# A change to a kernel

A Trainium2 kernel in raw Bass. Each change is traced through the code before it is run; then its result is given, and at the end why.

## The inputs

From the reference program:

~~~python
D_MODEL = 1024
BATCH = 1
SEQ = 512
DEPTH = 1
CHUNK = 64
D_RNN = 1024
RNN_BLOCKS = 16
RNN_BLOCK_DIM = D_RNN // RNN_BLOCKS
CONV_WIDTH = 4
LRU_C = 8.0
N_HEADS = 16
N_KV_HEADS = 4
HEAD_DIM = 64
D_ATTN = N_HEADS * HEAD_DIM
D_KV = N_KV_HEADS * HEAD_DIM
IDX_HEADS = 8
IDX_DIM = 64
TOPK_MAX = 256
D_FF = 4 * D_MODEL
N_BRANCHES = 2
EPS = 1e-6
SPLITS = (D_RNN, D_RNN, D_ATTN, D_KV, D_KV, IDX_HEADS * IDX_DIM, IDX_DIM, IDX_HEADS, N_BRANCHES * D_MODEL)
D_IN = D_RNN + D_RNN + D_ATTN + D_KV + D_KV + IDX_HEADS * IDX_DIM + IDX_DIM + IDX_HEADS + N_BRANCHES * D_MODEL
MEM_LEN = 256
GLA_HEADS = 4
GLA_DK = 64
GLA_DV = 128
GLA_RANK = 16
GLA_TAU = 16.0
GLA_CHUNK = 64
SWA_HEADS = 8
SWA_KV_HEADS = 2
SWA_DH = 64
WINDOW = 128
REL_BUCKETS = 32
REL_MAX_DIST = 128
CROSS_HEADS = 4
CROSS_DH = D_MODEL // CROSS_HEADS
D_FF_2 = 2816
CONV_WIDTH_2 = 3
GLA_KW = GLA_HEADS * GLA_DK
GLA_VW = GLA_HEADS * GLA_DV
SWA_QW = SWA_HEADS * SWA_DH
SWA_KVW = SWA_KV_HEADS * SWA_DH
def setup_inputs(seed=0):
    out = dict(first_inputs(seed))
    for name, value in second_inputs(seed + 1).items():
        if name != "x":
            out[name + "_2"] = value
    return out
def setup_inputs(seed=0):
    import zlib
    import numpy as np
    out = dict(_drawn_inputs(seed))
    spreads = {}
    factors = {'norm1_w': 3.591,
     'rg_ba': 8.0,
     'rg_bx': 8.0,
     'q_norm_w': 8.0,
     'k_norm_w': 8.0,
     'idx_k_norm_w': 6.307,
     'gate_b': 8.0,
     'norm2_w': 2.814,
     'norm_mix_2': 4.761,
     'b_alpha_2': 3.636,
     'gla_gain_2': 8.0,
     'sinks_2': 45.048,
     'norm_cross_2': 8.0,
     'norm_mem_2': 8.0,
     'norm_ffn_2': 15.76,
     'conv_b_2': 32.405,
     'norm_final_2': 8.076}
    for name, (base, spread) in spreads.items():
        noise = np.random.default_rng([zlib.crc32(name.encode()), seed]).standard_normal(out[name].shape)
        drawn = base * np.exp(spread * noise) if base else spread * noise
        out[name] = __import__('jax').numpy.asarray(drawn.astype(out[name].dtype))
    for name, factor in factors.items():
        out[name] = (out[name] * factor).astype(out[name].dtype)
    return out
~~~

## The kernel

This version passes the check below. Parts that the changes do not touch are left out, as marked.

~~~python
from contextlib import ExitStack
import numpy as np
import concourse.bass as bass
from concourse import mybir
F32 = mybir.dt.float32
F32R = mybir.dt.float32r
BF16 = mybir.dt.bfloat16
I32 = mybir.dt.int32
ALU = mybir.AluOpType
ACT = mybir.ActivationFunctionType
AX = mybir.AxisListType.X
ds = bass.ds
P = 128
T = 512
D = 1024
KT = D // P
QT = T // P
# ... lines 18 to 21 left out
J_IK = 0
J_IQ = 1
J_K = 5
J_Q = 7
J_RNN = 15
# ... lines 27 to 49 left out
UNSEEN = -2.0e38
TAKEN = -3.0e38
# ... lines 52 to 54 left out
MASKED = -1.0e30
# ... lines 56 to 61 left out
    def did(self, ins):
        ins.then_inc(self.sem, 1)
        self.n += 1
# ... lines 65 to 74 left out
def build(nc, w_all, x_t, mem_t, vecs, consts, rg_w, consts2, row_table, out):
    with ExitStack() as ctx:
        def sb(name, shape, dt=F32):
            return ctx.enter_context(nc.sbuf_tensor(name, shape, dt))
        def sem(name):
            return ctx.enter_context(nc.semaphore(name))
# ... lines 81 to 83 left out
        a_hi = sb("a_hi", [P, KT, T], F32R)
        a_lo = sb("a_lo", [P, KT, T], F32R)
# ... lines 86 to 91 left out
        masked = cst[:, P + 64:2 * P]
        halves = cst[:, 2 * P:2 * P + 2]
        ones2 = cst[:, 2 * P + 2:2 * P + 4]
        flip = cst[:, 2 * P + 4:3 * P + 4]
        in_chunk = cst[:, 3 * P + 4:4 * P + 4]
        eps, eps64 = cst[:, 4 * P + 4:4 * P + 5], cst[:, 4 * P + 5:4 * P + 6]
        rq = sb("rq", [P, QT, 16])
        small = sb("small", [P, 144])
        sq = sb("sq", [P, 2, T])
        acc = sb("acc", [P, T])
        rstd = sb("rstd", [P, T])
        rcol = sb("rcol", [P, QT, 8])
        arena = sb("arena", [P, 38, T])
        x = arena[:, 30:38, :]
        def tiles(i, n=1):
            return arena[:, i:i + n, :]
        def flat(ap):
            return ap.rearrange("p a b -> p (a b)")
        p1 = tiles(0, 17)
        score = tiles(17, 3)
# ... lines 112 to 119 stand in the diff
        prob_t = tiles(34, 4)
        v_raw = tiles(34, 2)
        mix = tiles(0, 8)
        gate = arena[:, 19, :]
        sg1 = tiles(20, 8)
        act_t = tiles(0, 2)
# ... lines 126 to 128 left out
        rg = [arena[:, 0, :], arena[:, 1, :]]
        rc = [arena[:, 2, :], arena[:, 3, :]]
        rr = [arena[:, 4, :], arena[:, 5, :]]
        ri = [arena[:, 6, :], arena[:, 7, :]]
        ra = [arena[:, 17, :], arena[:, 18, :]]
        rt = [arena[:, 8, :], arena[:, 19, :]]
# ... lines 135 to 169 left out
        o_out = tiles(8, 8)
        job_ps = [ctx.enter_context(nc.psum_tensor(f"job{i}", [P, T], F32)) for i in range(2)]
        s_ps = [ctx.enter_context(nc.psum_tensor(f"score{i}", [P, T], F32)) for i in range(3)]
        t_ps = [ctx.enter_context(nc.psum_tensor(f"turn{i}", [P, T], F32)) for i in range(2)]
        o_ps = ctx.enter_context(nc.psum_tensor("o", [P, T], F32))
# ... lines 175 to 180 left out
        sums = o_ps[:, 0:P].rearrange("p (t c) -> p t c", c=32)
# ... lines 182 to 185 left out
        def s(name):
            if name not in SEMS:
                SEMS[name] = sem(name)
            return SEMS[name]
        def vcol(name, i=0, n=1):
            if isinstance(i, int):
                return vec[:, VEC[name] + i:VEC[name] + i + n]
            return vec[:, ds(i + VEC[name], n)]
        def at(t, i):
            return t[:, i, :] if isinstance(i, int) else flat(t[:, ds(i, 1), :])
        block = ctx.enter_context(nc.Block())
        @block.sync
        def _(sp):
            for sl in range(SLOTS):
                if sl >= 1:
                    sp.wait_ge(x_landed[sl], 16)
                sp.dma_start(raw[:, sl], w_all[sl]).then_inc(raw_landed[sl], 16)
            with sp.Fori(1, J_END // SLOTS) as i:
                for sl in range(SLOTS):
# ... lines 205 to 210 stand in the diff
                for sl in range(SLOTS):
                    pool.wait_ge(s("hi_ready"), i * SLOTS + (sl + 1))
                    for piece in range(PIECES):
                        c = slice(piece * KT * P // PIECES, (piece + 1) * KT * P // PIECES)
                        nc.gpsimd.tensor_tensor(w_lo[:, sl, c], raw[:, sl, c], w_hi[:, sl, c].bitcast(F32),
# ... lines 216 to 218 left out
        iw = small[:, 64:96].rearrange("p (t h) -> p t h", h=8)
        top8 = small[:, 96:120]
        nmax, rsum, rinv = small[:, 120:124], small[:, 124:128], small[:, 128:132]
        kqn = small[:, 132:133]
        g_dec = small[:, 0:16].rearrange("p (a n) -> p a n", n=8)
        g_end = small[:, 16:32].rearrange("p (a n) -> p a n", n=8)
        w_max = [small[:, 32 + 4 * i:36 + 4 * i] for i in range(2)]
        w_sum = [small[:, 40 + 4 * i:44 + 4 * i] for i in range(2)]
# ... lines 227 to 232 stand in the diff
            def block_of(k, kts, hi, lo, n=T, last=7, pieces=False):
                sl, ps = k % SLOTS, bank(k)
                for kt in kts:
                    if pieces and kt % (KT // PIECES) == 0:
                        pe.wait_ge(s("lo_ready"), k * PIECES + kt * PIECES // KT + 1)
                    c = slice(kt * P, kt * P + P)
                    mm(ps[:, 0:n], w_hi[:, sl, c], hi[:, kt, 0:n], start=kt == 0, stop=False)
                    mm(ps[:, 0:n], w_hi[:, sl, c], lo[:, kt, 0:n], start=False, stop=False)
                    ins = mm(ps[:, 0:n], w_lo[:, sl, c], hi[:, kt, 0:n], start=False, stop=kt == last)
                return ins
            def early(k, m):
                return isinstance(m, int) and k + 4 * m < J_RNN
            def open_job(k, m=0):
                if not early(k, m):
                    pe.wait_ge(s("lo_ready"), m * (4 * PIECES) + (k + 1) * PIECES)
                if not (isinstance(m, int) and k + 4 * m < 5):
                    pe.wait_ge(s("job_taken"), 4 * m + (k - 1) if k > 6 else 2)
            def job(k, hi, lo, m=0, n=T, last=7, tiles_ready=None):
                open_job(k, m)
                if tiles_ready is None:
                    block_of(k, range(last + 1), hi, lo, n, last, early(k, m)).then_inc(s("job_done"), 1)
                    return
                counts, base = tiles_ready
                for kt in range(last + 1):
                    pe.wait_ge(counts, base + kt + 1)
                    ins = block_of(k, [kt], hi, lo, n, last, early(k, m))
                ins.then_inc(s("job_done"), 1)
# ... lines 260 to 263 left out
            def norm_sum(n):
                pe.wait_ge(s("acc_done"), 8 * n + 8)
                sum_stat(acc, 20, ones2).then_inc(s("norm_sum"), 1)
            def spread(ps, col, tokens=QT, rows=slice(0, P)):
                for t in range(tokens):
                    ins = mm(ps[rows, t * P:t * P + P],
                             rcol[:, t, col:col + 1].to_broadcast([P, rows.stop - rows.start]),
                             ident, start=True, stop=True)
                return ins
            def norm_job(n, k, hi, lo, width=T, tokens=QT):
                open_job(k)
                block_of(k, range(0, 5), hi, lo, width, 7, early(k, 0))
                pe.wait_ge(s("norm_inv"), n)
                spread(t_ps[0], 0, tokens).then_inc(s("norm_spread"), 1)
# ... lines 278 to 287 stand in the diff
                ins = tp(t_ps[1][:, t * P:t * P + P], p1[:, 0, t * P:t * P + P], ident)
            ins.then_inc(s("iw_turned"), 1)
            job(J_IQ + 3, a_hi, a_lo)
            pe.wait_ge(s("qk_inv"), 1)
            pe.wait_ge(s("rstd_ready"), 1)
# ... lines 293 to 318 stand in the diff
                             start=True, stop=True)
                ins.then_inc(s("qk_sum"), 1)
            job(J_RNN + 1, a_hi, a_lo)
            pe.wait_ge(s("qk_root"), 3)
            def rnn_gates(f):
# ... lines 324 to 326 left out
                for c in range(2):
                    ins = mm(rnn_ps[u][c][:], rgw[:, u, c * P:c * P + P], rc[u], start=True, stop=True)
                ins.then_inc(s("rnn_mm"), 1)
            for i in range(4):
                k = J_RNN + 4 * i
# ... lines 332 to 337 left out
            def turn_values():
                for c in range(2):
                    pe.wait_ge(s("job_taken"), J_V + c + 1)
# ... lines 341 to 343 left out
            def head(j):
# ... lines 345 to 370 left out
                tp(t_ps[1][:, 0:P], prob[:, 0, 0:P], ident).then_inc(s("att_turn"), 1)
                block_of(k, range(6, 8), hi, lo).then_inc(s("job_done"), 1)
# ... lines 373 to 381 left out
            pe.wait_ge(s("k_normed"), 2)
# ... lines 383 to 413 left out
            pe.wait_ge(s("job_taken"), J_IN2 + 1)
            mm(s_ps[2][:, 0:384], rel_rows, bucket, start=True, stop=True).then_inc(s("rel_mm"), 1)
# ... lines 416 to 419 left out
            pe.wait_ge(s("job_taken"), J_IN2 + 9)
# ... lines 421 to 560 left out
            sum_stat(acc, 20, ones2, 2).then_inc(s("norm_sum"), 1)
            norm_job(5, J_MEM + 1, a_hi, a_lo, MEM, 2)
            def cross_scores(c):
                pe.wait_ge(s("job_taken"), J_MEM + 2 * c + 2)
# ... lines 565 to 572 left out
            def turn_values(c):
                pe.wait_ge(s("job_taken"), J_MEM + 8 + 2 * c + 2)
# ... lines 575 to 591 left out
            def cross_values(c):
                pe.wait_ge(s("cv_ready"), c + 1)
                for k in range(2):
                    if c >= 1:
                        pe.wait_ge(s("clo_ready"), 2 * c + k - 1)
                    else:
                        pe.wait_ge(s("job_taken"), J_OC - 1 + k)
# ... lines 599 to 636 left out
            for gi, g in enumerate(FF2_GROUPS):
# ... lines 638 to 643 left out
                with pe.Fori(1 if gi == 0 else 0, g // 2) as i:
# ... lines 645 to 647 left out
                open_job(k)
                for kt in range(g - 2):
                    pe.wait_ge(s("hlo_ready"), done - g + kt + 1)
                    block_of(k, [kt], a_hi, a_lo, last=g - 1)
                open_job(k + 1)
                block_of(k + 1, range(g - 2), a_hi, a_lo, last=g - 1)
                for kt in (g - 2, g - 1):
                    pe.wait_ge(s("hlo_ready"), done - g + kt + 1)
                    ins = block_of(k, [kt], a_hi, a_lo, last=g - 1)
                ins.then_inc(s("job_done"), 1)
                block_of(k + 1, range(g - 2, g), a_hi, a_lo, last=g - 1).then_inc(s("job_done"), 1)
# ... lines 659 to 665 stand in the diff
        def _(act):
            fn = nc.scalar.activation
            def split(k, m=0):
                sl = k % SLOTS
                act.wait_ge(raw_landed[sl], 16 * m + 16 * (k // SLOTS + 1))
                if not (isinstance(m, int) and k + 4 * m < SLOTS):
                    act.wait_ge(s("job_done"), 4 * m + (k - 3))
                fn(w_hi[:, sl], raw[:, sl], ACT.Copy).then_inc(s("hi_ready"), 1)
            def norm_root(n, tokens=QT):
                act.wait_ge(s("norm_sum"), n)
                fn(rcol[:, 0:tokens, 0], sums[:, 0:tokens, 20], ACT.Sqrt, scale=1.0 / D, bias=eps).then_inc(
                    s("norm_root"), 1)
            def take_rstd(n, dst=None, w=T):
                act.wait_ge(s("norm_spread"), n)
                fn(rstd[:] if dst is None else dst, t_ps[0][:, 0:w], ACT.Copy).then_inc(s("rstd_ready"), 1)
            def square_tile(n, f, src):
                if 8 * n + f >= 2:
                    act.wait_ge(s("acc_done"), max(8 * n + f - 1, 1))
                fn(sq[:, f % 2, :], src, ACT.Square).then_inc(s("sq_ready"), 1)
            def prep(n, f, name, hi):
                square_tile(n, f, x[:, f, :])
                fn(hi[:, f, :], x[:, f, :], ACT.Copy, scale=vcol(name, f)).then_inc(s("xhi_ready"), 1)
# ... lines 688 to 695 left out
            fn(small[:, 0:8], vcol("lam", 0, 8), ACT.Abs).then_inc(s("lam_step"), 1)
            act.wait_ge(s("lam_step"), 1)
            fn(small[:, 0:8], small[:, 0:8], ACT.Exp, scale=-1.0).then_inc(s("lam_step"), 1)
            act.wait_ge(s("lam_step"), 2)
            fn(small[:, 0:8], small[:, 0:8], ACT.Ln, bias=1.0).then_inc(s("lam_step"), 1)
            for f in range(8):
                act.wait_ge(x_landed[f // 2], 16)
                fn(a_hi[:, f, :], x[:, f, :], ACT.Copy, scale=vcol("norm1", f)).then_inc(s("xhi_ready"), 1)
                if f == 0:
                    split(0)
            for f in range(8):
# ... lines 707 to 715 stand in the diff
            act.wait_ge(s("acc_done"), 8)
            fn(sq[:, 0, :], p1[:, 0, :], ACT.Square).then_inc(s("qk_sq"), 1)
            split(6)
            act.wait_ge(s("ik_sum"), 1)
            fn(rcol[:, :, 1], sums[:, :, 22], ACT.Sqrt, scale=1.0 / 64, bias=eps).then_inc(s("qk_root"), 1)
            act.wait_ge(s("iw_turned"), 1)
            fn(iw, t_ps[1][:].rearrange("p (t c) -> p t c", c=P)[:, :, 64:72], ACT.Copy,
# ... lines 723 to 754 stand in the diff
                u = f % 2
                act.wait_ge(s("job_taken"), J_RNN + 2 * f + 1)
                if f >= 2:
                    act.wait_ge(s("rnn_m"), f - 1)
                fn(rc[u], rx[u][:, PAD:PAD + T], ACT.Identity, scale=vcol("conv_w", f + 24),
                   bias=vcol("conv_b", f)).then_inc(s("conv_head"), 1)
            def gelu_square(f):
                act.wait_ge(s("job_taken"), J_RNN + 2 * f + 2)
                fn(sq[:, f % 2, :], rg[f % 2], ACT.Square, scale=GELU_ROOT).then_inc(s("gelu_sq"), 1)
            def gelu_tanh(f):
                act.wait_ge(s("gelu_p"), f + 1)
                fn(sq[:, f % 2, :], sq[:, f % 2, :], ACT.Tanh).then_inc(s("gelu_tanh"), 1)
            def rnn_decay(f):
# ... lines 768 to 771 left out
                fn(rr[u], rnn_ps[u][0][:], ACT.Tanh, scale=0.5, bias=scol(32, f)).then_inc(s("act_step"), 1)
                fn(ri[u], rnn_ps[u][1][:], ACT.Tanh, scale=0.5, bias=scol(40, f)).then_inc(s("rnn_tanh"), 1)
                act.wait_ge(s("rnn_tanh"), f + 1)
                fn(ra[u], rr[u], ACT.Exp, scale=scol(16, f), bias=scol(16, f)).then_inc(s("act_step"), 1)
                fn(rt[u], rr[u], ACT.Exp, scale=scol(8, f), bias=scol(8, f)).then_inc(s("act_step"), 1)
                fn(rr[u], rr[u], ACT.Tanh, scale=scol(24, f), bias=scol(24, f)).then_inc(s("rnn_a"), 1)
            def rnn_root(f):
                act.wait_ge(s("rnn_m"), f + 1)
                fn(rt[f % 2], rt[f % 2], ACT.Sqrt, scale=0.25).then_inc(s("rnn_root"), 1)
# ... lines 781 to 825 left out
            act.wait_ge(s("kv_zeroed"), 2)
            act.wait_ge(s("params_ready"), 1)
            for j in range(16):
# ... lines 829 to 838 left out
                if half == 0:
                    act.wait_ge(s("job_taken"), J_MIX + j + 1)
                    fn(gate, gate, ACT.Tanh, scale=0.5, bias=scol(48, f)).then_inc(s("gate_ready"), 1)
# ... lines 842 to 847 left out
            with act.Fori(0, 2) as i:
                for c in range(4):
                    split(J_G1 + 3 + c, i)
                    fn(at(b_hi, i * 4 + c), at(y_att, i * 4 + c), ACT.Copy).then_inc(s("yhi_ready"), 1)
                    act.wait_ge(s("job_taken"), i * 4 + (J_G1 + c + 1))
                    fn(at(sg1, i * 4 + c), at(sg1, i * 4 + c), ACT.Tanh, scale=0.5,
                       bias=scol(56, i * 4 + c)).then_inc(s("sg_ready"), 1)
            with act.Fori(0, 2) as i:
                for c in range(4):
                    split(J_OA + 3 + c, i)
                    act.wait_ge(s("mix_ready"), i * 4 + (c + 1))
                    fn(at(a_hi, i * 4 + c), at(mix, i * 4 + c), ACT.Copy, scale=0.5).then_inc(s("mhi_ready"), 1)
            for f in range(8):
                split(J_OUT + 3 + f)
                act.wait_ge(s("job_taken"), J_OUT + f + 1)
                prep(1, f, "norm2", b_hi)
            def ff_hidden(c, g, i):
                n = g * 8 + i * 4 + (c + 1)
                act.wait_ge(s("job_taken"), g * 16 + i * 4 + (J_FF + c + 1))
                fn(act_s[:, c % 2, :], act_t[:, c % 2, :], ACT.Square).then_inc(s("ff_sq"), 1)
                fn(at(a_hi, i * 4 + c), act_t[:, c % 2, :], ACT.Square).then_inc(s("fhi_ready"), 1)
# ... lines 869 to 1012 left out
            for f in range(8):
                split(J_OUT2 + 3 + f)
                act.wait_ge(s("job_taken"), J_OUT2 + f + 1)
# ... lines 1016 to 1023 left out
            act.wait_ge(s("acc_done"), 32)
            for f in range(8):
# ... lines 1026 to 1029 left out
                fn(sq[:, f % 2, 0:MEM], memx[:, f, :], ACT.Square).then_inc(s("memsq"), 1)
                fn(a_hi[:, f, 0:MEM], memx[:, f, :], ACT.Copy, scale=vcol("mem", f)).then_inc(s("memhi"), 1)
# ... lines 1032 to 1038 left out
            def cross_exp(c):
                act.wait_ge(s("cr_max"), c + 1)
                for q in range(QT):
                    fn(c_p[c % 2][:, q, :], bank2[c % 2][q // 2][:, q % 2 * 256:q % 2 * 256 + 256], ACT.Exp,
                       bias=w_max[c % 2][:, q:q + 1], scale=1 / 16,
# ... lines 1044 to 1049 left out
            def take_turned(c):
                for e in range(2):
                    act.wait_ge(s("cr_turn"), 2 * c + e + 1)
                    fn(c_pt[c][e], t_ps[e][:], ACT.Copy).then_inc(s("cr_pt"), 1)
# ... lines 1054 to 1092 left out
            for f in range(8):
                split(J_OC + 3 + f)
                act.wait_ge(s("job_taken"), J_OC + f + 1)
                prep(4, f, "ffn", b_hi)
            def ff2_pair(p, job0, i, f, m):
                for u in range(2):
                    act.wait_ge(s("job_taken"), i * 4 + (job0 + u + 1))
                    col = i * 2 + (22 * u + p)
                    fn(f_c[u], f_u[u][:, PAD:PAD + T], ACT.Identity, scale=vcol("conv_w2", col + 88),
                       bias=vcol("conv_b2", col)).then_inc(s("f_head"), 1)
# ... lines 1103 to 1105 left out
                fn(at(a_hi, i * 2 + f), f_h, ACT.Copy).then_inc(s("hhi_ready"), 1)
            k, done = J_FF2, 0
            for gi, g in enumerate(FF2_GROUPS):
# ... lines 1109 to 1123 left out
                if gi < len(FF2_GROUPS) - 1:
                    with act.Fori(0, 2) as i:
                        for c in range(4):
                            split(k + 3 + c, i)
                else:
                    for f in range(8):
                        if k + 3 + f < J_END:
                            split(k + 3 + f)
                        act.wait_ge(s("job_taken"), k + f + 1)
# ... lines 1133 to 1140 stand in the diff
        @block.vector
        def _(dve):
            v = nc.vector
            st = Steps(dve, s("dve_step"))
            did, settle = st.did, st.wait
            def stt(out_, a, sc, b, op0=ALU.mult, op1=ALU.mult):
                return v.scalar_tensor_tensor(out=out_, in0=a, scalar=sc, in1=b, op0=op0, op1=op1)
            def tt(out_, a, b, op):
                return v.tensor_tensor(out_, a, b, op)
            def ts(out_, a, s1, s2=None, op0=ALU.mult, op1=ALU.bypass):
                if s2 is None:
                    return v.tensor_scalar(out_, a, s1, None, op0)
                return v.tensor_scalar(out_, a, s1, s2, op0, op1)
            def done(k, m=0):
                dve.wait_ge(s("job_done"), 4 * m + (k + 1))
            def take(k, dst, m=0, w=T, by=None):
                done(k, m)
                tt(dst, bank(k)[:, 0:w], rstd[:] if by is None else by, ALU.mult).then_inc(s("job_taken"), 1)
            def norm_inverse(n, tokens=QT):
                dve.wait_ge(s("norm_root"), n)
                v.reciprocal(rcol[:, 0:tokens, 0], rcol[:, 0:tokens, 0]).then_inc(s("norm_inv"), 1)
                dve.wait_ge(s("rstd_ready"), n)
            def add_square(n, f):
                dve.wait_ge(s("sq_ready"), 8 * n + f + 1)
                if f == 0:
                    v.tensor_copy(acc[:], sq[:, 0, :]).then_inc(s("acc_done"), 1)
                else:
                    dve.wait_ge(s("acc_done"), 8 * n + f)
                    tt(acc[:], acc[:], sq[:, f % 2, :], ALU.add).then_inc(s("acc_done"), 1)
            def prep(n, f, name, hi, lo):
                add_square(n, f)
                lo_part(n, f, name, hi, lo)
            def lo_part(n, f, name, hi, lo):
                dve.wait_ge(s("xhi_ready"), 8 * n + f + 1)
                stt(lo[:, f, :], x[:, f, :], vcol(name, f), hi[:, f, :].bitcast(F32), ALU.mult,
                    ALU.subtract).then_inc(s("xlo_ready"), 1)
            dve.wait_ge(s("vec_landed"), 16)
            for f in range(8):
                dve.wait_ge(x_landed[f // 2], 16)
# ... lines 1180 to 1185 stand in the diff
            settle()
            did(tt(small[:, 8:16], small[:, 8:16], small[:, 0:8], ALU.add))
            settle()
            did(ts(half_lam, small[:, 8:16], -4.0))
            did(ts(neg_half_lam, small[:, 8:16], 4.0))
            settle()
            did(ts(small[:, 8:16], small[:, 8:16], -8.0))
            did(ts(half_ba, vcol("ba", 0, 8), 0.5))
            did(ts(half_bx, vcol("bx", 0, 8), 0.5))
            ts(half_gb, vcol("gate_b", 0, 16), 0.5).then_inc(s("params_ready"), 1)
# ... lines 1196 to 1234 stand in the diff
                    for t in range(3):
                        did(v.max(top8[:, 8 * t:8 * t + 8], score[:, t, 0:P * (t + 2)]))
                    settle()
# ... lines 1238 to 1261 stand in the diff
                    dve.wait_ge(s("conv_head"), f + 1) if j == 0 else settle()
                    ins = stt(rc[u], rx[u][:, PAD - 3 + j:PAD - 3 + j + T], vcol("conv_w", f + 8 * j),
                              rc[u], ALU.mult, ALU.add)
                    if j < 2:
                        did(ins)
                ins.then_inc(s("conv_done"), 1)
            def gelu_inner(f):
                u = f % 2
                dve.wait_ge(s("gelu_sq"), f + 1)
                stt(sq[:, u, :], sq[:, u, :], GELU_A, rg[u], ALU.add, ALU.mult).then_inc(s("gelu_p"), 1)
            def rnn_input(f):
# ... lines 1273 to 1276 left out
                stt(rt[u], rt[u], 1.0, rr[u], ALU.add, ALU.mult).then_inc(s("rnn_m"), 1)
                dve.wait_ge(s("gelu_tanh"), f + 1)
                did(stt(sq[:, u, :], sq[:, u, :], 1.0, rg[u], ALU.add, ALU.mult))
            def rnn_scan(f):
# ... lines 1281 to 1287 left out
                stt(rt[u], sq[:, u, :], 0.5, rr[u]).then_inc(s("rnn_y"), 1)
# ... lines 1289 to 1292 left out
            def att_scores(j):
                for e, qt in enumerate(ATT_ORDER):
                    w = P * (qt + 1)
                    dve.wait_ge(s("att_mm"), 4 * j + (4 if e == 2 else e + 1))
                    v.tensor_tensor_reduce(prob[:, qt, 0:w], score_of(qt), keep[:, qt, 0:w], rq[:, qt, j:j + 1],
                                           3.0e38, ALU.add, ALU.min, nmax[:, qt:qt + 1]).then_inc(s("att_max"), 1)
            def att_probabilities(j):
                for e, qt in enumerate(ATT_ORDER):
# ... lines 1301 to 1304 left out
                    ts(prob[:, qt, 0:w], prob[:, qt, 0:w], rinv[:, qt:qt + 1]).then_inc(s("att_prob"), 1)
            def att_turned(j):
# ... lines 1307 to 1309 left out
                did(v.tensor_copy(prob_t[:, 0, 0:P], t_ps[1][:, 0:P]))
                v.tensor_copy(prob_t[:, 0:2, P:2 * P], t_ps[1][:, P:3 * P].rearrange(
                    "p (k c) -> p k c", c=P)).then_inc(s("turn_dve"), 1)
            def att_gate(j):
                f, k = j // 2, J_MIX + j
                if j % 2 == 0:
                    take(k, gate)
                else:
                    done(k)
                    dve.wait_ge(s("gate_ready"), f + 1)
                    stt(mix[:, f, :], gate, 1.0, job_ps[k % 2][:], ALU.add, ALU.mult).then_inc(s("job_taken"), 1)
            for u in range(2):
                did(v.memset(rx[u][:, 0:PAD], 0.0))
            settle()
# ... lines 1324 to 1329 stand in the diff
                take(k + 3, rg[1])
                conv_tail(f + 1)
                gelu_inner(f)
                gelu_inner(f + 1)
                dve.wait_ge(s("conv_done"), f + 2)
                take(k + 4, rx[0][:, PAD:PAD + T] if i < 3 else v_raw[:, 0, :])
                rnn_input(f)
                rnn_input(f + 1)
                settle()
                take(k + 5, rg[0] if i < 3 else v_raw[:, 1, :])
# ... lines 1340 to 1366 left out
            with dve.Fori(0, 2) as i:
                began = st.enter(i, 0)
                for c in range(4):
# ... lines 1370 to 1373 left out
                    stt(at(sg1, f), at(sg1, f), 1.0, job_ps[(J_OA + c) % 2][:], ALU.add, ALU.mult).then_inc(
                        s("job_taken"), 1)
                    dve.wait_ge(s("job_taken"), i * 4 + (J_OA + c + 1))
                    tt(at(mix, f), at(mix, f), at(sg1, f), ALU.add).then_inc(s("mix_ready"), 1)
# ... lines 1378 to 1381 left out
            def add_to_x(k, f):
                done(k)
                tt(x[:, f, :], x[:, f, :], job_ps[k % 2][:], ALU.add).then_inc(s("job_taken"), 1)
                dve.wait_ge(s("job_taken"), k + 1)
# ... lines 1386 to 1389 left out
            def ff_hidden(c, g, i):
# ... lines 1391 to 1395 left out
                stt(act_t[:, c % 2, :], job_ps[k % 2][:], 0.0, rstd[:], ALU.max, ALU.mult).then_inc(
# ... lines 1397 to 1400 left out
            def ff_down(c, g, i):
                done(J_FF + 8 + c, g * 4 + i)
                xf = at(x, i * 4 + c)
                tt(xf, xf, job_ps[(J_FF + c) % 2][:], ALU.add).then_inc(s("job_taken"), 1)
# ... lines 1405 to 1430 left out
            for c in range(2):
                ts(g_bc[:, c, :], s_ps[c][:], vcol("b_alpha", c), 0.0, ALU.add, ALU.min).then_inc(
# ... lines 1433 to 1455 left out
            for c in range(2):
# ... lines 1457 to 1465 left out
                tt(g_ki[:, c, :], in2[:, 2 + c, :], sq[:, 0, :], ALU.mult).then_inc(s("g_ki_ready"), 1)
# ... lines 1467 to 1484 left out
            for n in range(7):
# ... lines 1486 to 1491 left out
                for h in range(4):
                    r = slice(64 * (h % 2), 64 * (h % 2) + 64)
                    new, add = g_st[r, h // 2, n + 1, :], t_ps[n % 2][r, h * P:h * P + P]
# ... lines 1495 to 1522 left out
            def swa_max(n):
                t, half = n // 2, n % 2
                head, pp, bank = t + 4 * half, s_p[half], banks[half]
                bias = s_bias[:, head, :]
# ... lines 1527 to 1534 left out
            def swa_inverse(n):
# ... lines 1536 to 1542 left out
                tt(pp[:, 1:4, :], pp[:, 1:4, :], w_inv[half][:, 1:4].unsqueeze(2).to_broadcast([P, 3, 256]),
                   ALU.mult).then_inc(s("swa_prob"), 1)
                ts(pp[:, 0, P:256], pp[:, 0, P:256], w_inv[half][:, 0:1]).then_inc(s("swa_prob"), 1)
# ... lines 1546 to 1571 left out
            for f in range(8):
                take(J_QC + f, c_q[:, f, :])
                dve.wait_ge(s("memsq"), f + 1)
                if f == 0:
                    v.tensor_copy(acc[:, 0:MEM], sq[:, 0, 0:MEM]).then_inc(s("memacc_done"), 1)
                else:
                    dve.wait_ge(s("memacc_done"), f)
                    tt(acc[:, 0:MEM], acc[:, 0:MEM], sq[:, f % 2, 0:MEM], ALU.add).then_inc(s("memacc_done"), 1)
# ... lines 1580 to 1583 left out
            def cross_max(c):
# ... lines 1585 to 1589 left out
                ts(w_max[c % 2], w_max[c % 2], -1.0 / 16).then_inc(s("cr_max"), 1)
            def cross_inverse(c):
                dve.wait_ge(s("cr_exp"), 4 * c + 4)
                v.reciprocal(w_inv[c % 2], w_sum[c % 2]).then_inc(s("cr_inv"), 1)
# ... lines 1594 to 1627 left out
            def ff2_pair(p, job0, i, f, m):
                for u in range(2):
                    take(job0 + u, f_u[u][:, PAD:PAD + T], m=i)
                    dve.wait_ge(s("job_taken"), i * 4 + (job0 + u + 1))
                    for j in range(2):
                        dve.wait_ge(s("f_head"), i * 4 + (2 * m + u + 1)) if j == 0 else settle()
# ... lines 1634 to 1640 left out
                tt(f_h, f_s, f_c[1], ALU.mult).then_inc(s("f_prod"), 1)
                dve.wait_ge(s("hhi_ready"), i * 2 + (m + 1))
                dve.wait_ge(s("f_prod"), i * 2 + (m + 1))
                tt(at(a_lo, i * 2 + f), f_h, at(a_hi, i * 2 + f).bitcast(F32), ALU.subtract).then_inc(
                    s("hlo_ready"), 1)
            k, before = J_FF2, 0
            for gi, g in enumerate(FF2_GROUPS):
# ... lines 1648 to 1651 left out
                with dve.Fori(first, g // 2) as i:
# ... lines 1653 to 1657 left out
                if gi < len(FF2_GROUPS) - 1:
                    with dve.Fori(0, 2) as i:
                        for c in range(4):
                            done(k + c, i)
                            xf = at(x, i * 4 + c)
                            tt(xf, xf, job_ps[(k + c) % 2][:], ALU.add).then_inc(s("job_taken"), 1)
# ... lines 1664 to 1674 stand in the diff
        w = np.concatenate([w, np.zeros((k, P - c % P), w.dtype)], axis=1)
    return w.reshape(k // P, P, -1, P).transpose(2, 1, 0, 3).reshape(-1, P, k)
def columns(a):
    return a.reshape(-1, P).T
def interleave(a, b):
    return np.stack([a, b], axis=1).reshape((-1,) + a.shape[1:])
def layout(i):
# ... lines 1682 to 1684 left out
    rx, rg, q, k, v, iq, ik, iw, g = np.split(w, cuts, axis=1)
# ... lines 1686 to 1696 left out
    gq, gk, gv, gr, ga, sq, sk, sv = np.split(w2, np.cumsum((256, 256, 512, 512, 16, 512, 128)), axis=1)
    swa = [t + 4 * half for t in range(4) for half in range(2)]
    sq = sq.reshape(D, 8, 64)[:, swa].reshape(D, 512)
# ... lines 1700 to 1706 left out
    for g8 in FF2_GROUPS:
        jobs.append(interleave(up[n:n + g8], up[22 + n:22 + n + g8]))
        rows = down[P * n:P * (n + g8)]
        rows = np.concatenate([rows, np.zeros((D - rows.shape[0], D), f32)], axis=0)
# ... lines 1711 to 1743 left out
    rel = np.zeros((P, P), f32)
# ... lines 1745 to 1765 left out
~~~

## The check

Each version is built for the chip and then run in the instruction-level simulator with its race detector on. The run must end, and the outputs must be finite and agree with the reference within bounds. A version can fail by a data race, a semaphore race, a deadlock, NaN or inf, wrong values, a read of memory that it has not written, or a refusal by the build. The simulator fills memory that was never written with NaN and refuses most reads of bytes that still belong to an earlier tile.

## Change 1, to the kernel above

~~~diff
--- before.py
+++ after.py
@@ -112,8 +112,8 @@
         kz = tiles(20, 4)
         vz = tiles(24, 4).rearrange("p g (t c) -> p g t c", c=P)
         keep = flat(tiles(28, 2)).bitcast(BF16).rearrange("p (t c) -> p t c", c=T)
-        ikz = tiles(30, 2)
-        rel = tiles(32, 2)
+        ik = arena[:, 30, :]
+        rel = tiles(32, 4)
         q_raw = tiles(9, 8)
         y_att = tiles(Y_ATT, 8)
         prob = tiles(30, 4)
@@ -205,6 +205,10 @@
                     sp.wait_ge(s("lo_ready"), i * (SLOTS * PIECES) + (sl + 1 - SLOTS) * PIECES)
                     sp.dma_start(raw[:, sl], w_all[ds(i * SLOTS + sl, 1)].rearrange("a p c -> p (a c)")).then_inc(
                         raw_landed[sl], 16)
+            for f in (0, 2, 4, 6):
+                sp.wait_ge(s("out_ready"), f + 1)
+                sp.dma_start(out[f], o_out[:, f, :]).then_inc(s("out_stored"), 16)
+            sp.wait_ge(s("out_stored"), 128)
         @block.gpsimd
         def _(pool):
             with pool.Fori(0, J_END // SLOTS) as i:
@@ -227,6 +231,7 @@
         w_snk = [small[:, 48 + 4 * i:52 + 4 * i] for i in range(2)]
         w_inv = [small[:, 56 + 4 * i:60 + 4 * i] for i in range(2)]
         neg_sinks = small[:, 64:72]
+        idx_banks = ((s_ps[0], s_ps[1]), (s_ps[2], t_ps[1]))
         @block.tensor
         def _(pe):
             mm, tp = nc.tensor.matmul, nc.tensor.transpose
@@ -278,10 +283,10 @@
                 block_of(k, range(5, 8), hi, lo, width, 7, early(k, 0)).then_inc(s("job_done"), 1)
             job(J_IK, a_hi, a_lo, tiles_ready=(s("xlo_ready"), 0))
             job(J_IQ, a_hi, a_lo)
+            job(J_IQ + 1, a_hi, a_lo)
             pe.wait_ge(s("const_landed"), 16)
             norm_sum(0)
-            norm_job(1, J_IQ + 1, a_hi, a_lo)
-            job(J_IQ + 2, a_hi, a_lo)
+            norm_job(1, J_IQ + 2, a_hi, a_lo)
             pe.wait_ge(s("qk_sq"), 1)
             sum_stat(sq[:, 0], 22, halves).then_inc(s("ik_sum"), 1)
             for t in range(QT):
@@ -293,26 +298,42 @@
             spread(t_ps[0], 1).then_inc(s("qk_spread"), 1)
             job(J_K, a_hi, a_lo)
             job(J_K + 1, a_hi, a_lo)
+            def idx_pair(m):
+                t, i = 1 + m // 4, m % 4
+                if m >= 2:
+                    pe.wait_ge(s("idx_relu"), 2 * m - 2)
+                for h in range(2):
+                    r = slice(64 * h, 64 * h + 64)
+                    mm(idx_banks[m % 2][h][:, 0:P * (t + 1)], p1[r, J_IQ + i, t * P:t * P + P],
+                       ik[r, 0:P * (t + 1)], start=True, stop=True).then_inc(s("idx_mm"), 1)
+            def idx_job(k, pairs):
+                open_job(k)
+                for g in range(4):
+                    ins = block_of(k, range(2 * g, 2 * g + 2), a_hi, a_lo, pieces=True)
+                    if g < 3 and g < len(pairs):
+                        idx_pair(pairs[g])
+                ins.then_inc(s("job_done"), 1)
+                if len(pairs) > 3:
+                    idx_pair(pairs[3])
             pe.wait_ge(s("ik_landed"), 16)
             pe.wait_ge(s("job_taken"), 5)
-            for n in range(24):
-                t, h = 1 + n // 8, n % 8
-                if n >= 3:
-                    pe.wait_ge(s("idx_relu"), n - 2)
-                mm(s_ps[n % 3][:, 0:P * (t + 1)], p1[:, J_IQ + h // 2, t * P:t * P + P],
-                   ikz[:, h % 2, 0:P * (t + 1)], start=True, stop=True).then_inc(s("idx_mm"), 1)
+            pe.wait_ge(s("iw_ready"), 1)
+            idx_pair(0)
+            idx_pair(1)
+            idx_job(J_Q, range(2, 6))
             for c in range(2):
                 pe.wait_ge(s("qk_sq"), c + 2)
                 sum_stat(sq[:, 1 - c], 16 + 2 * c, halves).then_inc(s("qk_sum"), 1)
-            job(J_Q, a_hi, a_lo)
-            pe.wait_ge(s("ik_normed"), 1)
-            pe.wait_ge(s("iw_ready"), 1)
-            pe.wait_ge(s("qk_inv"), 2)
-            for c in range(2):
-                spread(t_ps[c], 4 + 2 * c, rows=slice(0, 64))
-                spread(t_ps[c], 5 + 2 * c, rows=slice(64, 128)).then_inc(s("qk_spread"), 1)
             for k in range(8):
-                job(J_Q + k + 1, a_hi, a_lo)
+                if k < 2:
+                    idx_job(J_Q + k + 1, range(6 + 4 * k, min(10 + 4 * k, 12)))
+                    pe.wait_ge(s("qk_inv"), 2)
+                    if k == 1:
+                        pe.wait_ge(s("k_normed"), 1)
+                    spread(t_ps[0], 4 + 2 * k, rows=slice(0, 64))
+                    spread(t_ps[0], 5 + 2 * k, rows=slice(64, 128)).then_inc(s("qk_spread"), 1)
+                else:
+                    job(J_Q + k + 1, a_hi, a_lo)
                 pe.wait_ge(s("qk_sq"), k + 4)
                 for t in range(QT):
                     ins = mm(sums[:, t, 2 * k:2 * k + 2], sq[:, (k + 1) % 2, t * P:t * P + P], halves,
@@ -659,7 +680,13 @@
                 for c in range(2, 8):
                     job(k + c, a_hi, a_lo, last=g - 1)
                 k += 8
-            norm_sum(5)
+            pe.wait_ge(s("acc_done"), 47)
+            for t in range(QT):
+                mm(sums[:, t, 20:22], acc[:, t * P:t * P + P], ones2, start=True, stop=False)
+                if t == 0:
+                    pe.wait_ge(s("sq_ready"), 48)
+                ins = mm(sums[:, t, 20:22], sq[:, 1, t * P:t * P + P], ones2, start=False, stop=True)
+            ins.then_inc(s("norm_sum"), 1)
             pe.wait_ge(s("norm_inv"), 7)
             spread(t_ps[0], 0).then_inc(s("norm_spread"), 1)
         @block.scalar
@@ -707,9 +734,9 @@
                 if f in (0, 3, 6):
                     split(1 + f // 3)
                 square_tile(0, f, x[:, f, :])
+            split(4)
             act.wait_ge(s("const_landed"), 16)
             norm_root(1)
-            split(4)
             take_rstd(1)
             split(5)
             act.wait_ge(s("job_taken"), 1)
@@ -723,32 +750,41 @@
                scale=float((64 ** -0.5) * (8 ** -0.5))).then_inc(s("iw_ready"), 1)
             split(7)
             act.wait_ge(s("ik_normed"), 1)
-            act.dma_start(ikz[64:128, 1, :], ikz[0:64, 0, :]).then_inc(s("ik_landed"), 16)
+            act.dma_start(ik[64:128], ik[0:64]).then_inc(s("ik_landed"), 16)
             split(8)
             split(9)
-            for n in range(24):
-                t = 1 + n // 8
-                act.wait_ge(s("idx_mm"), n + 1)
-                if n >= 2:
-                    act.wait_ge(s("idx_acc"), n - 1)
-                fn(rel[:, n % 2, 0:P * (t + 1)], s_ps[n % 3][:, 0:P * (t + 1)], ACT.Relu).then_inc(s("idx_relu"), 1)
-                if n == 12:
-                    act.wait_ge(s("job_taken"), J_K + 1)
-                    fn(sq[:, 1, :], p1[:, J_K, :], ACT.Square).then_inc(s("qk_sq"), 1)
-            act.wait_ge(s("job_taken"), J_K + 2)
-            fn(sq[:, 0, :], p1[:, J_K + 1, :], ACT.Square).then_inc(s("qk_sq"), 1)
-            act.wait_ge(s("qk_sum"), 2)
-            fn(rcol[:, :, 4:8], sums[:, :, 16:20], ACT.Sqrt, scale=1.0 / 64, bias=eps).then_inc(s("qk_root"), 1)
-            with act.Fori(0, 2) as i:
-                for c in range(4):
-                    split(J_Q + 3 + c, i)
-                    act.wait_ge(s("job_taken"), i * 4 + (J_Q + c + 1))
-                    act.wait_ge(s("qk_sum"), i * 4 + (c + 1))
-                    fn(sq[:, (c + 1) % 2, :], at(q_raw, i * 4 + c), ACT.Square).then_inc(s("qk_sq"), 1)
+            def idx_relu(m):
+                t = 1 + m // 4
+                for n in (2 * m, 2 * m + 1):
+                    act.wait_ge(s("idx_mm"), n + 1)
+                    if n >= 4:
+                        act.wait_ge(s("idx_acc"), n - 3)
+                    fn(rel[:, n % 4, 0:P * (t + 1)], idx_banks[m % 2][n % 2][:, 0:P * (t + 1)],
+                       ACT.Relu).then_inc(s("idx_relu"), 1)
+            def q_square(c):
+                act.wait_ge(s("job_taken"), J_Q + c + 1)
+                act.wait_ge(s("qk_sum"), c + 1)
+                fn(sq[:, (c + 1) % 2, :], q_raw[:, c, :], ACT.Square).then_inc(s("qk_sq"), 1)
+            for c in range(2):
+                act.wait_ge(s("job_taken"), J_K + c + 1)
+                fn(sq[:, 1 - c, :], p1[:, J_K + c, :], ACT.Square).then_inc(s("qk_sq"), 1)
+            for m in range(12):
+                idx_relu(m)
+                if m in (2, 6, 10):
+                    split(J_Q + 3 + m // 4)
+                if m == 6:
+                    act.wait_ge(s("qk_sum"), 2)
+                    fn(rcol[:, :, 4:8], sums[:, :, 16:20], ACT.Sqrt, scale=1.0 / 64, bias=eps).then_inc(
+                        s("qk_root"), 1)
+                if m == 8:
+                    q_square(0)
+            for c in range(1, 8):
+                split(J_Q + 5 + c)
+                q_square(c)
             act.wait_ge(s("qk_sum"), 10)
             fn(rq[:], sums[:, :, 0:16], ACT.Sqrt, bias=eps64).then_inc(s("qk_root"), 1)
-            split(J_RNN + 3)
-            split(J_RNN + 4)
+            for k in range(J_Q + 13, J_RNN + 5):
+                split(k)
             def scol(c0, f):
                 return small[:, c0 + f:c0 + f + 1] if isinstance(f, int) else small[:, ds(f + c0, 1)]
             def conv_head(f):
@@ -1133,8 +1169,7 @@
                         square_tile(5, f, x[:, f, :])
                 k += 8
             norm_root(7)
-            take_rstd(7)
-            for f in range(8):
+            for f in (1, 3, 5, 7):
                 act.wait_ge(s("out_ready"), f + 1)
                 act.dma_start(out[f], o_out[:, f, :]).then_inc(s("out_stored"), 16)
             act.wait_ge(s("out_stored"), 128)
@@ -1180,6 +1215,10 @@
                 lo_part(0, f, "norm1", a_hi, a_lo)
             for f in range(8):
                 add_square(0, f)
+            norm_inverse(1)
+            take(J_IK, p1[:, 0, :])
+            take(J_IQ, p1[:, 1, :])
+            take(J_IQ + 1, p1[:, 2, :])
             dve.wait_ge(s("const_landed"), 16)
             did(ts(small[:, 8:16], vcol("lam", 0, 8), -1.0, 0.0, ALU.mult, ALU.max))
             dve.wait_ge(s("lam_step"), 3)
@@ -1196,39 +1235,48 @@
             did(tt(kqn, vcol("kn"), vcol("qn"), ALU.mult))
             v.memset(kz, 0.0).then_inc(s("kv_zeroed"), 1)
             v.memset(vz, 0.0).then_inc(s("kv_zeroed"), 1)
-            did(v.memset(ikz, 0.0))
-            norm_inverse(1)
-            take(J_IK, p1[:, 0, :])
-            take(J_IQ, p1[:, 1, :])
-            take(J_IQ + 1, p1[:, 2, :])
             dve.wait_ge(s("qk_root"), 1)
             v.reciprocal(rcol[:, :, 1], rcol[:, :, 1]).then_inc(s("qk_inv"), 1)
             take(J_IQ + 2, p1[:, 3, :])
             dve.wait_ge(s("qk_spread"), 1)
             dve.wait_ge(s("job_taken"), 1)
             settle()
-            stt(ikz[0:64, 0, :], p1[0:64, 0, :], vcol("ikn")[0:64], t_ps[0][0:64, :]).then_inc(s("ik_normed"), 1)
+            stt(ik[0:64], p1[0:64, 0, :], vcol("ikn")[0:64], t_ps[0][0:64, :]).then_inc(s("ik_normed"), 1)
             for k in (J_IQ + 3, J_K, J_K + 1):
                 take(k, p1[:, k, :])
+            def idx_acc(m):
+                t = 1 + m // 4
+                w = P * (t + 1)
+                for n in (2 * m, 2 * m + 1):
+                    h = n % 8
+                    dve.wait_ge(s("idx_relu"), n + 1)
+                    if h == 0:
+                        ts(score[:, t - 1, 0:w], rel[:, n % 4, 0:w], iw[:, t, h:h + 1]).then_inc(s("idx_acc"), 1)
+                    else:
+                        dve.wait_ge(s("idx_acc"), n)
+                        stt(score[:, t - 1, 0:w], rel[:, n % 4, 0:w], iw[:, t, h:h + 1], score[:, t - 1, 0:w],
+                            ALU.mult, ALU.add).then_inc(s("idx_acc"), 1)
+            def key_norm(c):
+                dve.wait_ge(s("qk_spread"), c + 2)
+                settle()
+                did(stt(kz[0:64, 2 * c, :], p1[0:64, J_K + c, :], kqn[0:64], t_ps[0][0:64, :]))
+                stt(kz[64:128, 2 * c + 1, :], p1[64:128, J_K + c, :], kqn[64:128],
+                    t_ps[0][64:128, :]).then_inc(s("k_normed"), 1)
             dve.wait_ge(s("iw_ready"), 1)
-            for n in range(24):
-                t, h = 1 + n // 8, n % 8
-                w = P * (t + 1)
-                dve.wait_ge(s("idx_relu"), n + 1)
-                if h == 0:
-                    ts(score[:, t - 1, 0:w], rel[:, n % 2, 0:w], iw[:, t, h:h + 1]).then_inc(s("idx_acc"), 1)
-                else:
-                    dve.wait_ge(s("idx_acc"), n)
-                    stt(score[:, t - 1, 0:w], rel[:, n % 2, 0:w], iw[:, t, h:h + 1], score[:, t - 1, 0:w],
-                        ALU.mult, ALU.add).then_inc(s("idx_acc"), 1)
+            for m in range(12):
+                idx_acc(m)
+                if m == 6:
+                    take(J_Q, q_raw[:, 0, :])
+                if m == 8:
+                    dve.wait_ge(s("qk_root"), 2)
+                    v.reciprocal(rcol[:, :, 4:8], rcol[:, :, 4:8]).then_inc(s("qk_inv"), 1)
+                if m == 10:
+                    key_norm(0)
+                    take(J_Q + 1, q_raw[:, 1, :])
             dve.wait_ge(s("idx_acc"), 24)
             for t in (1, 2, 3):
                 w = P * (t + 1)
                 did(tt(score[:, t - 1, w - 64:w], score[:, t - 1, w - 64:w], unseen, ALU.add))
-            dve.wait_ge(s("qk_root"), 2)
-            v.reciprocal(rcol[:, :, 4:8], rcol[:, :, 4:8]).then_inc(s("qk_inv"), 1)
-            dve.wait_ge(s("kv_zeroed"), 2)
-            take(J_Q, q_raw[:, 0, :])
             for c in range(8):
                 for _ in range(TOP_K // 8 // 8):
                     settle()
@@ -1238,24 +1286,10 @@
                     for t in range(3):
                         did(v.match_replace(score[:, t, 0:P * (t + 2)], top8[:, 8 * t:8 * t + 8],
                                             score[:, t, 0:P * (t + 2)], TAKEN))
-                if c < 7:
+                if 1 <= c < 7:
                     take(J_Q + c + 1, q_raw[:, c + 1, :])
-                if c < 2:
-                    dve.wait_ge(s("qk_spread"), c + 2)
-                    settle()
-                    did(stt(kz[0:64, 2 * c, :], p1[0:64, J_K + c, :], kqn[0:64], t_ps[c][0:64, :]))
-                    stt(kz[64:128, 2 * c + 1, :], p1[64:128, J_K + c, :], kqn[64:128],
-                        t_ps[c][64:128, :]).then_inc(s("k_normed"), 1)
-            settle()
-            did(v.memset(keep[:, 0, 0:64], 0.0))
-            did(v.tensor_copy(keep[:, 0, 64:P], masked))
-            for t in (1, 2, 3):
-                w = P * (t + 1)
-                did(ts(keep[:, t, 0:w], score[:, t - 1, 0:w], (UNSEEN + TAKEN) / 2, MASKED, ALU.is_gt, ALU.mult))
-            dve.wait_ge(s("qk_root"), 3)
-            did(v.reciprocal(rq[:], rq[:]))
-            settle()
-            did(ts(rq[:], rq[:], -1.0))
+                if c == 1:
+                    key_norm(1)
             def conv_tail(f):
                 u = f % 2
                 for j in range(3):
@@ -1324,6 +1358,16 @@
             take(J_RNN, rx[0][:, PAD:PAD + T])
             take(J_RNN + 1, rg[0])
             conv_tail(0)
+            settle()
+            did(v.memset(keep[:, 0, 0:64], 0.0))
+            did(v.tensor_copy(keep[:, 0, 64:P], masked))
+            for t in (1, 2, 3):
+                w = P * (t + 1)
+                did(ts(keep[:, t, 0:w], score[:, t - 1, 0:w], (UNSEEN + TAKEN) / 2, MASKED, ALU.is_gt, ALU.mult))
+            dve.wait_ge(s("qk_root"), 3)
+            did(v.reciprocal(rq[:], rq[:]))
+            settle()
+            did(ts(rq[:], rq[:], -1.0))
             for i in range(4):
                 k, f = J_RNN + 4 * i, 2 * i
                 take(k + 2, rx[1][:, PAD:PAD + T])
@@ -1664,11 +1708,14 @@
                 else:
                     for f in range(8):
                         add_to_x(k + f, f)
-                        add_square(5, f)
+                        if f < 7:
+                            add_square(5, f)
                 k += 8
-            norm_inverse(7)
+            dve.wait_ge(s("norm_root"), 7)
+            v.reciprocal(rcol[:, :, 0], rcol[:, :, 0]).then_inc(s("norm_inv"), 1)
+            dve.wait_ge(s("norm_spread"), 7)
             for f in range(8):
-                stt(o_out[:, f, :], x[:, f, :], vcol("final", f), rstd[:]).then_inc(s("out_ready"), 1)
+                stt(o_out[:, f, :], x[:, f, :], vcol("final", f), t_ps[0][:]).then_inc(s("out_ready"), 1)
 def pack(w, cols=None):
     k, c = w.shape
     if c % P:
~~~

### Trace

1. The diff in order.
 - Buffers: `ikz` (arena 30-31) becomes `ik` (arena 30); `rel` grows to arena 32-35.
 - Sync engine: stores even output tiles and waits `out_stored` ≥ 128.
 - `idx_banks`: pairs (s0,s1) and (s2,t1).
 - PE start: `J_IQ+1` moves before `norm_sum(0)`; `norm_job(1, …)` now carries job 3.
 - PE index phase: `idx_pair` (64-row matmuls) and `idx_job`; key spreads both go to `t_ps[0]`.
 - PE end: the last norm sum is split between `acc` and `sq[:,1]`.
 - ACT: `split(4)` moves up; new relu, square and split order; no last `take_rstd`; odd stores only.
 - DVE: norm and takes 0-2 earlier; takes of J_Q and J_Q+1 and the key norm woven in; `keep` and `rq` moved after `conv_tail(0)`; final multiply reads `t_ps[0]`.

2. Is arena 30 or 32-35 still x when overwritten? The x tiles are read by ACT itself and by DVE `lo_part`. Job 0 on PE waits `xlo_ready` up to 8, and ACT writes `rel` only after `idx_mm`. DVE writes `ik` after its own `acc_done` waits, and after `rstd_ready`, which follows ACT's squares. `v_raw` (34-35) is written by DVE much later, after `idx_acc` 24. Closed.

3. Start-up. `split(4)` waits `job_done` ≥ 1; job 0 needs only split(0) and `xlo_ready`, no norm. Job 2 needs split(2), already issued. `norm_job(1,3)` needs split(3), issued at f=6. DVE goes straight to `norm_inverse(1)`, fed by `norm_root(1)`; PE spreads inside job 3, ACT copies `rstd`, and DVE takes 0, 1, 2. Then split(5) needs `job_done` 2, split(6) needs 3, split(7) needs 4: jobs 1, 2, 3, none waiting on those splits. `ik_sum` follows `qk_sq` 1. No cycle.

4. `ik`. DVE writes `ik[0:64]`, ACT waits `ik_normed` and copies by DMA to `ik[64:128]`; PE waits `ik_landed` 16, which covers both halves and also replaces the removed PE wait on `ik_normed` for reuse of `t_ps[0]`. Head n=2m+h uses `p1` tile J_IQ+m%4, rows 64h; n%8 = 2(m%4)+h and t = 1+m//4, matching `idx_acc`. Zero-padding is no longer needed since K is 64 rows. Both operands start at the same partition.

5. Could two row tiles collide in one bank? The Trainium skill's PSUM page says different row tiles may not write the same bank at once. Pair m uses two distinct banks, pair m+1 the other two, and pair m+2 waits `idx_relu` ≥ 2(m+2)-2 = 2m+2, both relus of pair m. Banks s0-s2 held early jobs: `job_taken` ≥ 5 precedes. t1 held the iw turn: `iw_ready` precedes. Closed.

6. `rel` ring: relu n waits `idx_acc` ≥ n-3, so n-4 was consumed. n=4 waits 1; n=23 waits 20. Correct.

7. Deadlock across PE, ACT, DVE in the index phase.
 - Job 7: `job_taken` 6 is met; pairs 2,3,4 interleave; pair 4 waits `idx_relu` 6; pair 5 follows `job_done` 8.
 - ACT at m=2: split(10) needs `job_done` 7, met. At m=6: split(11) needs 8, met, as pair 6 lies in job 8. `qk_sum` 2 was issued before job 8.
 - DVE at m=6 takes job 7. ACT at m=8: `q_square(0)` waits `job_taken` 8, given after `idx_acc(6)`. DVE at m=8 waits `qk_root` 2, issued by ACT at m=6.
 - PE after job 8 and pair 9: `qk_inv` 2, then `qk_sq` 4 from `q_square(0)`. Job 9 then opens on `job_taken` 8; pairs 10 and 11 follow.
 - ACT m=10: split(12) needs `job_done` 9, met. DVE m=10: `qk_spread` 2 is met, then take(8).
 - PE k=1 waits `k_normed` 1 before rewriting `t_ps[0]`; the second key norm waits `qk_spread` 3.
 No wait points back.

8. Tail of the splits: c=1..7 gives splits 13..19; split(12+c) waits `job_done` 9+c, so job 8+c at k=c, which needs only `qk_sq` c+3 from `q_square(c-1)`. The numbering holds for c=1 (job 9), c=4 and c=7 (job 15). The following range is `range(20, 20)`, empty; the old code also ended at split 19. DVE takes 9..14 at c=1..6, so `job_taken` 15 meets `q_square(7)`.

9. `sq` reuse: `q_square(c)` writes `sq[(c+1)%2]` after `qk_sum` ≥ c+1, the last reader of that half. The `sums` bank: ACT's root at m=6 precedes `q_square(0)`, which PE awaits before writing there again. Closed.

10. The wait on `kv_zeroed` before writing `kz` is gone, and `settle()` reaches only as far as the last `did` step (kqn), which precedes the memset. Is memset then key write unordered? By m=10 DVE has waited `idx_acc` counts from instructions issued after both memsets; the PSUM page calls VectorE's queue strict FIFO. Closed.

11. `keep` now reads `score` (17-19) after `conv_tail(0)` has raised `conv_done` 1. `ra` and `rt[1]` alias 17-19. Can ACT's `rnn_decay(0)` write arena 17 first? `gelu_inner(0)` on DVE comes after `conv_tail(1)`, hence after take(J_RNN+2), itself after `keep`. `conv_head(1)` on ACT waits that take. Whether `rnn_decay(0)` stands behind `conv_head(1)` or `gelu_tanh(0)` lies in omitted lines; the pairwise DVE order suggests it does. Where `rx` lives is also omitted. Nothing printed shows a race.

12. `rq`: `qk_root` 3 comes after `qk_sum` 10, which needs no later DVE step beyond take(14). No cycle.

13. Final norm. DVE adds squares f=0..6, so `acc_done` reaches 47; ACT's square 7 waits 46 and writes `sq[:,1]`. PE waits 47 and then `sq_ready` 48. Each t opens with start=True and closes before the next t clears the bank's bits; the data stay. `norm_spread` 7 orders DVE's read of `t_ps[0]`. The multiply has one PSUM tensor input, legal. x[7] is waited in `add_to_x`. No remaining printed wait needs `rstd_ready` 7.

14. Stores: four on each queue, 8·16 = 128. Both waits ask for the full total, so partial increments cannot meet them. Each store waits its own `out_ready`.

15. No printed line fails. The riskiest new access is the late `score` read in step 11, closed in the printed code only through take(J_RNN+2) standing after `keep`, with ACT's order unseen. The row-tiled matmuls are closed by `idx_banks` and `idx_relu`. The forecast is a pass.

Verdict before the run: it passes the check (chance of passing: 80 in 100).

### Result

The version passed the check.

## Why change 1 passed

A near version deadlocked:

~~~text
DeadlockException: Deadlock detected!
simulate(): machine quiescent with 25 timeline(s) still parked — deadlock:
  Core 0: ACT waits for PE, PE waits for ACT.
  The program has branches, so an instruction said to be still to come may never run.
  Core 0: ACT is stuck at I-6476 (EventSemaphore, just before kernel.py:762): idx_mm (Sem128) is 20 and must be >= 21. PE I-510 (Matmult, kernel.py:307) would add 1, but comes 11 instructions after I-497, where PE is stuck; 3 more instructions would add to it.
  Core 0: PE is stuck at I-497 (Matmult, kernel.py:339): qk_sq (Sem11
~~~

From that version to this one:

~~~diff
--- before.py
+++ after.py
@@ -777,5 +777,5 @@
                     fn(rcol[:, :, 4:8], sums[:, :, 16:20], ACT.Sqrt, scale=1.0 / 64, bias=eps).then_inc(
                         s("qk_root"), 1)
-                if m == 10:
+                if m == 8:
                     q_square(0)
             for c in range(1, 8):
@@ -1272,6 +1272,6 @@
                     v.reciprocal(rcol[:, :, 4:8], rcol[:, :, 4:8]).then_inc(s("qk_inv"), 1)
                 if m == 10:
+                    key_norm(0)
                     take(J_Q + 1, q_raw[:, 1, :])
-            key_norm(0)
             dve.wait_ge(s("idx_acc"), 24)
             for t in (1, 2, 3):
~~~

The weakest place is the loop ACT → PE → ACT around `q_square(0)`. PE runs `idx_job` for k = 0 with pairs 6 to 9, bringing `idx_mm` to 20. It then executes `pe.wait_ge(s("qk_sq"), k + 4)`, so it needs 4. The two key squares and the index-key square give only 3; the fourth is `q_square(0)`. Pairs 10 and 11 lie in the next `idx_job`, behind that wait.

`if m == 8:` before `q_square(0)` keeps it right. `idx_relu(8)` needs `idx_mm` 18, which pair 8 supplies inside job 8. The square's other waits, `job_taken` 8 (DVE's take at m = 6) and `qk_sum` 1, are met earlier.

The near version had `if m == 10:`. There `idx_relu(10)` comes first and needs `idx_mm` 21, the first matmul of pair 10. The message says exactly this: `idx_mm` is 20 and must reach 21, while PE is stuck on `qk_sq`. The message is cut off there, so the value 4 comes from the code. I-510 would add the increment, 11 instructions after the stuck I-497. The diff's other move, `key_norm(0)` into DVE's m = 10 step, is no part of this cycle: PE's wait on `k_normed` stands at k = 1, behind pairs 10 and 11.

The rule shows in the message, which puts I-510 behind the stuck I-497: each engine's stream meets its waits in program order.

The trace in hindsight. The forecast was right. Step 7 decided it: it places `q_square(0)` at m = 8 ahead of PE's `qk_sq` 4 and has pairs 10 and 11 come only after job 9 opens; the near version closed a cycle at exactly that place. Step 8's "needs only" leaves out `open_job`'s wait on `job_taken` 7+c, which DVE's takes meet. Step 15 ranks the late `score` read as riskiest, while the near run points to step 7's wait.

Step 5 leans on `bank(k)`, whose lines are left out; step 11 on the unseen `rnn_decay` order and place of `rx`; step 10 on taking strict FIFO as completion order for the `kz` memset. The pass settles these three for the simulator only; a chip run of them was not run.

To carry over. When matmul pairs are woven between jobs and another engine's work is woven between its relus, list for each wait the highest pair already issued ahead of it. The square that frees PE must stand before the first relu whose pair lies behind PE's wait.
